# A change to a kernel

A Trainium2 kernel in raw Bass. Each change is traced through the code before it is run; then its result is given, and at the end why.

## The inputs

From the reference program:

~~~python
D_MODEL = 1024
BATCH = 1
SEQ = 256
DEPTH = 1
DEC_BATCH = 1
DEC_SEQ = 1024
PAST_LEN = 256
GRID_W = 64
N_DIR = 2
HG_WIDTH = 512
HG_HEADS = 4
HG_DK = 128
HG_DV = HG_WIDTH // HG_HEADS
HG_CHUNK = 16
LRU_WIDTH = 512
LRU_BLOCKS = 8
LRU_BLOCK = LRU_WIDTH // LRU_BLOCKS
LRU_C = 8.0
CONV_W = 4
CONV_LEFT = 2
D_FF = 4 * D_MODEL
EPS = 1e-6
POS_BASE = 10000.0
HG_QF = N_DIR * HG_HEADS * HG_DK
SPLITS = (HG_QF, 2 * HG_QF, 2 * HG_QF + HG_WIDTH, 2 * HG_QF + 2 * HG_WIDTH,
          2 * HG_QF + 2 * HG_WIDTH + LRU_WIDTH)
IN_COLS = 2 * HG_QF + 2 * HG_WIDTH + 2 * LRU_WIDTH
MIX_WIDTH = HG_WIDTH + LRU_WIDTH
kernel_name = "hybrid_hgrn2_rglru_diffusion_step"
_drawn_inputs = setup_inputs
def setup_inputs(seed: int = 0) -> dict:
    key = jax.random.key(seed)
    ks = jax.random.split(key, 26)
    def nrm(k, shape, s):
        return jax.random.normal(k, shape, jnp.float32) * s
    a8 = jax.random.uniform(ks[20], (DEPTH, N_DIR, LRU_WIDTH), jnp.float32, minval=0.9, maxval=0.999)
    a = a8 ** (1.0 / LRU_C)
    lam = jnp.log(a) - jnp.log1p(-a)
    return {
        'x_prompt': nrm(ks[0], (BATCH, SEQ, D_MODEL), 1.0),
        'x_sample': nrm(ks[1], (DEC_BATCH, DEC_SEQ, D_MODEL), 1.0),
        'c': nrm(ks[2], (DEC_BATCH, D_MODEL), 1.0),
        'state_hgrn': nrm(ks[3], (DEC_BATCH, DEPTH, N_DIR, HG_HEADS, HG_DK, HG_DV), 0.3),
        'state_rglru': nrm(ks[4], (DEC_BATCH, DEPTH, N_DIR, LRU_WIDTH), 0.5),
        'c_ctx': nrm(ks[5], (D_MODEL,), 1.0),
        'w_ada': nrm(ks[6], (DEPTH, D_MODEL, 6 * D_MODEL), 0.5 * D_MODEL ** -0.5),
        'b_ada': nrm(ks[7], (DEPTH, 6 * D_MODEL), 0.02),
        'norm1_gain': 1.0 + nrm(ks[8], (DEPTH, D_MODEL), 0.02),
        'norm2_gain': 1.0 + nrm(ks[9], (DEPTH, D_MODEL), 0.02),
        'w_in': nrm(ks[10], (DEPTH, D_MODEL, IN_COLS), D_MODEL ** -0.5),
        'hg_lb_logits': nrm(ks[11], (DEPTH + 1, N_DIR, HG_HEADS, HG_DK), 0.5),
        'hg_norm_gain': 1.0 + nrm(ks[12], (DEPTH, HG_HEADS, HG_DV), 0.02),
        'conv_w': nrm(ks[13], (DEPTH, CONV_W, LRU_WIDTH), CONV_W ** -0.5),
        'conv_b': nrm(ks[14], (DEPTH, LRU_WIDTH), 0.02),
        'lru_wa': nrm(ks[15], (DEPTH, N_DIR, LRU_BLOCKS, LRU_BLOCK, LRU_BLOCK), LRU_BLOCK ** -0.5),
        'lru_ba': nrm(ks[16], (DEPTH, N_DIR, LRU_WIDTH), 0.02),
        'lru_wx': nrm(ks[17], (DEPTH, N_DIR, LRU_BLOCKS, LRU_BLOCK, LRU_BLOCK), LRU_BLOCK ** -0.5),
        'lru_bx': nrm(ks[18], (DEPTH, N_DIR, LRU_WIDTH), 0.02),
        'lru_lambda': lam,
        'w_out': nrm(ks[21], (DEPTH, MIX_WIDTH, D_MODEL), MIX_WIDTH ** -0.5),
        'w_ff1': nrm(ks[22], (DEPTH, D_MODEL, D_FF), D_MODEL ** -0.5),
        'w_ff2': nrm(ks[23], (DEPTH, D_FF, D_MODEL), D_FF ** -0.5),
        'final_gain': 1.0 + nrm(ks[24], (D_MODEL,), 0.02),
    }
def setup_inputs(seed=0):
    import zlib
    import numpy as np
    out = dict(_drawn_inputs(seed))
    spreads = {}
    factors = {'state_hgrn': 64.0,
     'state_rglru': 3.594,
     'norm1_gain': 3.32,
     'norm2_gain': 18.345,
     'hg_norm_gain': 23.437,
     'lru_ba': 21.96,
     'lru_bx': 8.0,
     'final_gain': 24.529}
    for name, (base, spread) in spreads.items():
        noise = np.random.default_rng([zlib.crc32(name.encode()), seed]).standard_normal(out[name].shape)
        drawn = base * np.exp(spread * noise) if base else spread * noise
        out[name] = __import__('jax').numpy.asarray(drawn.astype(out[name].dtype))
    for name, factor in factors.items():
        out[name] = (out[name] * factor).astype(out[name].dtype)
    return out
~~~

## The kernel

This version passes the check below. Parts that the changes do not touch are left out, as marked.

~~~python
import concourse.bass as bass
from concourse import mybir
from contextlib import ExitStack
F32 = mybir.dt.float32
F32R = mybir.dt.float32r
I32 = mybir.dt.int32
ALU = mybir.AluOpType
ACT = mybir.ActivationFunctionType
P = 128
D_MODEL = 1024
CTX, LAT = 256, 1024
TOKENS = CTX + LAT
GRID_W = 64
KT = D_MODEL // P
IN_BLOCKS, FF_BLOCKS, ADA_BLOCKS = 32, 32, 48
HEADS, DIRS = 4, 2
CHUNKS = TOKENS // P
CTX_CHUNKS = CTX // P
# ... lines 19 to 31 left out
    VEC[_name] = _at
    _at += _n
# ... lines 34 to 40 stand in the diff
AREA = BASE + 3328
class Ctx:
    pass
def ds(at, n=1):
    return bass.ds(at, n)
def peeled(eng, n, body):
    body(0)
    with eng.Fori(1, n) as i:
        body(i)
def first(i):
    return isinstance(i, int) and i == 0
def is_last(h):
    return isinstance(h, int) and h == HEADS - 1
def wait_apart(g, eng, sem, value):
    eng.wait_ge(sem, value)
    eng.wait_ge(g.constants_ready, 1)
# ... lines 57 to 63 left out
        last = nc.tensor.matmul(bank[32 * j:32 * j + 2, 0:n], g.cond_s[:, k, :], tile[:, j * n:(j + 1) * n],
                                start=(k == 0), stop=(k == KT - 1))
# ... lines 66 to 76 left out
def modulation_and_input(nc, g, a):
    ctx = ExitStack()
    with ctx:
        sem = lambda n: ctx.enter_context(nc.semaphore(n))
# ... lines 81 to 90 left out
        x_in = [sem(f"x_in{c}") for c in range(CHUNKS)]
        turned, moved, squared, halved, added, summed = (
            sem(n) for n in ("turned", "moved", "squared", "halved", "added", "summed"))
        rooted, rstd_ready, spread, rstd_all_ready = (
            sem(n) for n in ("rooted", "rstd_ready", "spread", "rstd_all_ready"))
# ... lines 96 to 99 left out
        EARLY_CHUNKS = 6
# ... lines 101 to 160 left out
        def _(pe):
# ... lines 162 to 169 left out
            def sums(c):
                pe.wait_ge(added, c + 1)
                part = int(c >= EARLY_CHUNKS)
# ... lines 173 to 217 left out
        def _(dve):
# ... lines 219 to 222 left out
            def move(c):
# ... lines 224 to 231 left out
                for r in range(2):
                    row = 2 * (c - CTX_CHUNKS) + r
# ... lines 234 to 370 left out
def split_weights(nc, act, dve, i, s, ring):
    if act is not None:
# ... lines 373 to 375 left out
        nc.scalar.activation(ring.hi[:, s, :], ring.raw[:, s, :], ACT.Copy).then_inc(ring.hi_ready[s], 1)
# ... lines 377 to 380 left out
class Ring:
    def __init__(self, nc, name, kb, sem=None, raw_slots=2):
        if sem is not None:
            two = lambda n: [sem(f"{name}{n}{s}") for s in range(2)]
# ... lines 385 to 392 left out
(S_SELF, S_LEVELS, S_HALF32, S_HALF64, S_KEYS, S_ADD, S_ADD2, S_OUT, S_OUT2, S_SUM, S_SPREAD) = (
    0, 1, 6, 7, 8, 9, 10, 11, 12, 13, 14)
# ... lines 395 to 405 left out
LATE_BANKS = (2, 4, 5, 6, 7)
STATE_ORDER = ((0, 0), (1, 0), (0, 1), (1, 2), (0, 2), (1, 1))
class Banks:
# ... lines 409 to 418 stand in the diff
        uses += [("lru", d, ax, b) for d in range(DIRS) for ax in range(2) for b in range(3)]
        self.where, self.count = {}, dict.fromkeys(MIX_BANKS, 0)
        for i, name in enumerate(uses):
# ... lines 422 to 426 left out
    def bank(self, name):
        return self.where[name][0]
    def wait_free(self, eng, h, name):
        b, n = self.where[name]
        eng.wait_ge(self.free[b], h * self.count[b] + n + 1)
    def wait_full(self, eng, h, name):
        b, n = self.where[name]
        eng.wait_ge(self.full[b], h * self.count[b] + n + 1)
    def wait_read(self, eng, h, name):
        b, n = self.where[name]
        eng.wait_ge(self.free[b], h * self.count[b] + n + 2)
    def filled(self, ins, name):
        ins.then_inc(self.full[self.bank(name)], 1)
    def read(self, ins, name):
        ins.then_inc(self.free[self.bank(name)], 1)
# ... lines 442 to 462 left out
class FeedForward:
    SHIFT = slice(CTX, CTX + 2)
    HALF = LAT // 2
# ... lines 466 to 475 left out
    TURN_BANKS = ((1, 2), (5, 6))
# ... lines 477 to 480 left out
    def __init__(self, nc, g, a, sem):
        self.nc, self.g, self.a = nc, g, a
        kb = lambda n: n + 0.125
        both = lambda n, shape, lo, hi: (at(nc, n + "_raw", shape, F32, lo), at(nc, n + "_lo", shape, F32R, lo),
# ... lines 485 to 489 left out
        half = [P, KT // 2, self.HALF]
# ... lines 491 to 516 left out
        self.inverted, self.spread, self.rstd_ready, self.xa = own(
            "inverted", "spread", "rstd_ready", "xa")
# ... lines 519 to 536 left out
        self.read, self.scaled, self.relu, self.made, self.stored = (
            four(n) for n in ("read", "scaled", "relu", "made", "stored"))
# ... lines 539 to 557 left out
    def bank(self, i):
        return self.g.bank[self.BANK_OF[i]]
# ... lines 560 to 786 left out
    def vector_pair(self, dve, p, q, last=False):
# ... lines 788 to 828 left out
    def scalar_pair(self, act, p, q, last=False):
# ... lines 830 to 857 left out
    def sync_pair(self, sp, p, q, last=False):
# ... lines 859 to 944 left out
    def place(self, u, last=False):
# ... lines 946 to 954 left out
    def y_banks(self, i):
        pairs = self.TURN_BANKS if i < 8 else ((3, 4), (7, 0))
# ... lines 957 to 959 left out
        last = self.PAIRS - 1
# ... lines 961 to 1049 left out
    def tensor(self, pe, late_added):
# ... lines 1051 to 1057 left out
        def group(n, tiles, following, last=False, between=lambda u: None):
            for u in range(self.UNITS):
# ... lines 1060 to 1064 left out
                for i, (f, slot, turn) in enumerate(tiles):
# ... lines 1066 to 1068 left out
                    ins = exact_product(nc, self.unit_bank(u)[:, 0:tn], self.down[slot][2][:, cols], self.down[slot][1][:, cols],
# ... lines 1070 to 1085 left out
        def turns(u):
            for i in range(CHUNKS):
                if self.turn_after(i) == u:
                    turn(i)
# ... lines 1090 to 1092 left out
    def vector(self, dve):
# ... lines 1094 to 1141 left out
        def add(n, u, last=False):
# ... lines 1143 to 1165 left out
        def scale(i):
# ... lines 1167 to 1171 left out
            for half in range(2):
                part = slice(half * D_MODEL // 2, (half + 1) * D_MODEL // 2)
                nc.vector.scalar_tensor_tensor(self.y[:, order[i], part], self.y_banks(i)[half][:, :], self.y_rstd[:, i:i + 1],
                                               self.gain[:, part], ALU.mult, ALU.mult).then_inc(self.y_scaled, 1)
# ... lines 1176 to 1189 left out
def small_constants(nc, dve, g, small, done, from_act):
    count = [0]
    def link(ins):
        count[0] += 1
        ins.then_inc(done, 1)
# ... lines 1195 to 1219 left out
def projections_and_mixers(nc, g, a):
    ctx = ExitStack()
    with ctx:
        ctx.enter_context(nc.cleanup_on_exit())
        sem = lambda n: nc.alloc_semaphore("mx_" + n)
        two = lambda n: [sem(f"{n}{s}") for s in range(2)]
        buf = lambda n, shape, kb, dt=F32: at(nc, "mx_" + n, shape, dt, kb + 0.125)
        row = [P, TOKENS]
        norm = FirstNorm(nc, g, sem)
        ring, spilled = g.in_ring, sem("spilled")
        raw_in, lo_ready, used = ring.raw_in, ring.lo_ready, ring.used
# ... lines 1231 to 1239 stand in the diff
        v_tok = buf("v_tok", [P, CHUNKS, P], at_row(8))
        k_tok = [buf("k_tok0", [P, CHUNKS, P], at_row(9)), buf("k_tok1", [P, CHUNKS, P], at_row(10))]
        state = [buf("state0", [P, CHUNKS, P], at_row(11)), buf("state1", [P, CHUNKS, P], at_row(12))]
        lx, lg = buf("lx", row, at_row(13)), buf("lg", row, at_row(14))
        o_sq, o_gain = buf("o_sq", row, at_row(1)), buf("o_gain", row, at_row(3))
        xc = buf("xc", row, at_row(4))
        r = [buf("r0", row, at_row(5)), buf("r1", row, at_row(9))]
        ig = [buf("ig0", row, at_row(8)), buf("ig1", row, at_row(10))]
        dec, sq = buf("dec", row, at_row(11)), buf("sq", row, at_row(12))
        tiles = {T_LX: lx, T_LG: lg, T_V: v, T_GATE: gate, T_Q0: q[0], T_F0: f[0], T_Q1: q[1], T_F1: f[1]}
        diag = buf("diag", [P, CHUNKS, 32], 197)
# ... lines 1251 to 1255 left out
        masks = buf("masks", [P, MASKS, 32], 201.5)
        small = buf("small", [P, 16, 8], 203)
        bias, bias_ready = buf("bias", [P, 2, 2], 203.5), sem("bias_ready")
# ... lines 1259 to 1269 left out
        late_lo = [buf("late_lo0", row, at_row(7), F32R), buf("late_lo1", row, at_row(14), F32R)]
        tile_hi = buf("tile_hi", row, at_row(8), F32R)
        lb, one_lb, neg_lb = (small[:, i, :] for i in range(3))
        ada_in, conditioned, rows_ready, rows_turned, mod_done = (
            two("ada_in"), sem("conditioned"), sem("rows_ready"), sem("rows_turned"), sem("mod_done"))
        amp_ready = sem("amp_ready")
        stored = two("stored")
        unit_full, staged = two("unit_full"), two("staged")
        bk = Banks(sem)
        tile_in = {t: sem(f"tile_in{t}") for t in SPILLED}
        const_in, states_in, lru_w_in = sem("const_in"), sem("states_in"), sem("lru_w_in")
# ... lines 1281 to 1286 stand in the diff
            sem("head_done"), sem("head_stored"), sem("tile_done"), sem("tile_stored"), sem("last_stored"),
            sem("lru_stored"))
        conv, lru_exp, ix_ready, gap_ready, gap_root, u_ready, scanned, lg_ready = (
            sem("conv"), sem("lru_exp"), sem("ix_ready"), sem("gap_ready"), sem("gap_root"), sem("u_ready"),
            sem("scanned"), sem("lg_ready"))
        early_in = [sem(f"early_in{b}") for b in range(3)]
        x_in = two("x_in")
        out_in = [sem(f"out_in{i}") for i in range(3)]
        out_hi_ready, out_lo_ready = sem("out_hi_ready"), sem("out_lo_ready")
        early_full, early_added, late_full, late_added = (
# ... lines 1297 to 1315 stand in the diff
                    if u >= SLOTS - LEAD:
                        with_step(h, u, last, h, u + LEAD - SLOTS)
                    elif first(h):
                        project(h, u, last)
                    else:
                        with_step(h, u, last, h - 1, u + LEAD)
            for h in range(HEADS):
# ... lines 1323 to 1330 stand in the diff
        def _(sp):
            def load_tile(h, t):
# ... lines 1333 to 1346 left out
            def load_x(m):
                sp.dma_start(g.x[:, m, :], g.x_scratch[:, m * TOKENS:(m + 1) * TOKENS]).then_inc(x_in[m % 2], 16)
# ... lines 1349 to 1370 left out
            def project(h, u, last):
                load_tiles(h, u)
                if last and u == 22:
                    for s in range(2):
                        sp.wait_ge(lo_ready[s], IN_BLOCKS // 2)
                    load_x(0)
                    sp.wait_ge(conditioned, IN_BLOCKS - 1)
                    sp.dma_start(out_raw[0][:, :], a["w_out"][0, :, :]).then_inc(out_in[0], 16)
                    sp.wait_ge(head_stored, (HEADS - 1) * 32)
                    sp.wait_ge(tile_stored, (HEADS - 1) * 32)
                if last and u in (22, 23):
                    sp.wait_ge(unit_full[u - 22], IN_BLOCKS)
                    load_early(u - 22)
                j = u // 3
                if u % 3 == 0 and not (first(h) and j == 0):
                    if j + 1 < PER_HEAD:
                        load_modulation(h, j + 1)
                    elif not last:
                        load_modulation(h + 1, 0)
                if u % 3 == 1:
                    if first(h) and j == 0:
                        pass
                    elif j + 2 < PER_HEAD:
                        load_weights(h, j + 2)
                    elif not last:
                        load_weights(h + 1, j + 2 - PER_HEAD)
            def mix(h, step):
                if step == 5:
# ... lines 1399 to 1407 left out
                    for ax, w in enumerate(("lru_wa", "lru_wx")):
                        for half in range(2):
                            part = slice(64 * half, 64 * half + 64)
# ... lines 1411 to 1470 left out
        def _(act):
# ... lines 1472 to 1483 left out
            def project(h, u, last):
# ... lines 1485 to 1508 left out
                if b == 0:
                    nc.scalar.activation(bias[:, s, :], g.bank[unit_bank(h, u)][:, CTX:CTX + 2], ACT.Copy).then_inc(bias_ready, 1)
# ... lines 1511 to 1524 left out
                if u == 14:
                    if first(h):
                        act.wait_ge(small_dve, SMALL_STEPS)
                    for d in range(DIRS):
                        act.wait_ge(tile_in[(T_F0, T_F1)[d]], h * 16 + 16)
                        nc.scalar.activation(f[d][:, :], f[d][:, :], ACT.Sigmoid).then_inc(sig_ready, 1)
                if last and u == 22:
                    act.wait_ge(stored[0], HEADS * 32)
                    out_weights(0)
                if u == 18:
                    act.wait_ge(tile_in[T_GATE], h * 16 + 16)
                    nc.scalar.activation(gate[:, :], gate[:, :], ACT.Silu).then_inc(gate_ready, 1)
# ... lines 1537 to 1548 stand in the diff
                        rows, cols = slice(32 * j, 32 * j + 32), slice(32 * (j ^ 1), 32 * (j ^ 1) + 32)
                        ins = nc.scalar.activation(
                            scores[rows, :, cols], g.bank[bk.bank(("half32",))][rows, 0:CHUNKS * 32].rearrange(
                                "p (c t) -> p c t", t=32), ACT.Copy)
                    bk.read(ins, ("half32",))
                if step == S_HALF64:
                    for part in range(2):
                        bk.wait_full(act, h, ("half64", part))
                        for j in range(2):
                            rows, cols = slice(64 * j, 64 * j + 64), slice(64 * (1 - j), 64 * (1 - j) + 64)
                            ins = nc.scalar.activation(
                                scores[rows, 5 * part:5 * part + 5, cols],
# ... lines 1561 to 1567 stand in the diff
                    ins.then_inc(placed, 1)
                if step == S_KEYS:
                    for d, n in STATE_ORDER:
                        c0, kc = GROUPS[n]
                        to_sbuf(h, ("kt", d, n), flat(k_tok[d], c0, kc), kc * P)
# ... lines 1573 to 1594 left out
                if step == S_GATES:
                    act.wait_ge(head_done, h + 1)
                    nc.scalar.activation(late_hi[0][:, :], gate[:, :], ACT.Copy).then_inc(late_hi_ready, 1)
                if step in (S_GATES + 1, S_GATES + 4):
                    d = (step - S_GATES) // 4
                    if d:
                        act.wait_ge(scanned, h * 7 + 2)
# ... lines 1602 to 1620 left out
            def out_weights(m):
                i = out_slot(m)
                act.wait_ge(out_in[i], (m + 1) // 2 * 16 if m else 16)
                nc.scalar.activation(out_hi[i][:, :], out_raw[i][:, :], ACT.Copy).then_inc(out_hi_ready, 1)
            def out(step):
# ... lines 1626 to 1633 left out
                if step == S_LATE_WEIGHTS:
                    act.wait_ge(late_in, 32)
                    nc.scalar.activation(late_w_hi[:, :, :, :], late_raw[:, :, :, :], ACT.Copy
                                         ).then_inc(late_w_hi_ready, 1)
            norm.scalar(act)
            turns(act, project, mix, out)
            for s in range(2):
                act.wait_ge(stored[s], HEADS * 32)
        @block.tensor
# ... lines 1643 to 1649 stand in the diff
                if not (first(h) and u < 6):
                    if b == 0:
                        pe.wait_ge(lo_ready[s], i + 1)
                    if b == 2:
                        pe.wait_ge(staged[s], i * 3 + 1)
                    elif s == 1:
                        pe.wait_ge(staged[0], i * 3 + b + 2)
# ... lines 1657 to 1670 stand in the diff
                    modulation(h, j)
            def modulation(h, j):
# ... lines 1673 to 1676 left out
            def turn_rows(h):
                pe.wait_ge(rows_ready, h * 4 + 4)
                for b in range(2):
# ... lines 1680 to 1706 stand in the diff
                    for n, (c0, kc) in enumerate(GROUPS):
                        transpose(h, ("vt", n), v, c0, kc)
                if step == S_SELF:
                    bk.wait_free(pe, h, ("diag",))
                    pe.wait_ge(q_ready, h * 2 + 2)
                    pe.wait_ge(kf_ready, h * 4 + 4)
                    for c in range(CHUNKS):
                        for j in range(4):
                            for d in range(DIRS):
                                ins = nc.tensor.matmul(
                                    g.bank[bk.bank(("diag",))][32 * j:32 * j + 32, c * 32:(c + 1) * 32],
# ... lines 1718 to 1727 stand in the diff
                            ins = nc.tensor.matmul(g.bank[bk.bank(("half32",))][32 * j:32 * j + 32, c * 32:(c + 1) * 32],
                                                   blocks(k[d], c, 32, j), blocks(q[d], c, 32, j ^ 1),
# ... lines 1730 to 1736 stand in the diff
                        for c in range(5):
                            for d in range(DIRS):
                                ins = nc.tensor.matmul(g.bank[bk.bank(name)][64 * d:64 * d + 64, c * 64:(c + 1) * 64],
                                                       blocks(k[d], 5 * part + c, 64, d),
                                                       blocks(q[d], 5 * part + c, 64, 1 - d), start=True, stop=True)
                        bk.filled(ins, name)
                if step == S_KEYS:
                    pe.wait_ge(qk_ready, h * QK_N + QK_N)
                    for d, n in STATE_ORDER:
                        transpose(h, ("kt", d, n), k[d], *GROUPS[n])
                if step in (S_ADD, S_ADD2):
                    for d, n in (STATE_ORDER[:4], STATE_ORDER[4:])[step - S_ADD]:
                        c0, kc = GROUPS[n]
                        name = ("ds", d, n)
                        bk.wait_read(pe, h, ("kt", d, n))
                        bk.wait_free(pe, h, name)
                        for c in range(kc):
                            ins = nc.tensor.matmul(g.bank[bk.bank(name)][:, c * P:(c + 1) * P], k_tok[d][:, c0 + c, :],
                                                   v_tok[:, c0 + c, :], start=True, stop=True)
                        bk.filled(ins, name)
                if step in (S_OUT, S_OUT2):
                    pe.wait_ge(placed, h + 1)
                    pe.wait_ge(states_in, h * 32 + 32)
                    for n in ((0,), (1, 2))[step - S_OUT]:
# ... lines 1761 to 1764 left out
                        for c in range(kc):
# ... lines 1766 to 1769 left out
                            ins = nc.tensor.matmul(out, state[1][:, c0 + c, :], q[1][:, at_c], start=False, stop=True)
# ... lines 1771 to 1787 left out
            def out(step):
                for u in early_units(step):
# ... lines 1790 to 1800 left out
                    for i, k in enumerate(EARLY):
                        ins = exact_product(nc, g.bank[u % 2][:, 0:n], out_hi[i_out][:, k * P:(k + 1) * P],
                                            out_lo[i_out][:, k * P:(k + 1) * P], early_block(early_hi, b)[:, i, :],
                                            early_block(early_lo, b)[:, i, :], i == 0, i == 5)
                    ins.then_inc(early_full, 1)
                    if u == 0:
# ... lines 1807 to 1813 stand in the diff
                j, b = divmod(u, 3)
                if b == 0 and not (last and j == PER_HEAD - 1) and not (first(h) and j < 2):
                    split_weights(nc, None, dve, h * (PER_HEAD // 2) + (j + 1) // 2, 1 - j % 2, ring)
                if first(h) and u == 0:
                    split_weights(nc, None, dve, 1, 0, ring)
                if first(h) and u == S_SMALL:
                    small_constants(nc, dve, g, small, small_dve, small_act)
                if u == 1 and not first(h):
                    modulation_columns(h - 1)
                if last and u == 23:
                    out_weights(0)
                if u in (15, 18):
                    if not first(h):
                        if u == 15:
                            dve.wait_ge(ix_ready, h * 2)
                        else:
                            dve.wait_ge(tile_done, h)
                    for d in ((0,), (1,))[u // 18]:
                        at_h = ds(h + 4 * d)
                        dve.wait_ge(sig_ready, h * 2 + d + 1)
                        nc.vector.tensor_scalar(k[d][:, :], f[d][:, :], neg_lb[:, at_h], one_lb[:, at_h],
                                                ALU.mult, ALU.add).then_inc(kf_ready, 1)
                        nc.vector.tensor_scalar(f[d][:, :], f[d][:, :], one_lb[:, at_h], lb[:, at_h],
                                                ALU.mult, ALU.add).then_inc(kf_ready, 1)
            def modulation_columns(h):
                dve.wait_ge(rows_turned, h + 1)
                modulation_add(nc, g, g.bank[2], REST, 16 + h * PER_HEAD, 2).then_inc(mod_done, 1)
# ... lines 1841 to 1867 stand in the diff
                    bk.wait_full(dve, h, name)
                    if n:
# ... lines 1870 to 1872 left out
                    for i, (c, into) in enumerate(todo):
# ... lines 1874 to 1876 left out
                        ins = nc.vector.scalar_tensor_tensor(
                            last_state[d][:, :] if into is None else state[d][:, into, :], state[d][:, c, :],
# ... lines 1879 to 1882 left out
                        else:
                            ins.then_inc(state_step, 1)
# ... lines 1885 to 1889 left out
            def convolve(h, taps):
                for tap in taps:
                    if tap == CONV_LEFT:
                        nc.vector.tensor_scalar(xc[:, :], lx[:, :], g.v("conv_w", h + 4 * tap), g.v("conv_b", h),
                                                ALU.mult, ALU.add).then_inc(conv, 1)
# ... lines 1895 to 1902 left out
            def scan(h, d):
                dve.wait_ge(gap_root, h * 2 + d + 1)
                dve.wait_ge(ix_ready, h * 2 + d + 1)
                nc.vector.tensor_tensor(ig[d][:, :], ig[d][:, :], sq[:, :], ALU.mult).then_inc(u_ready, 1)
                dve.wait_ge(u_ready, h * 2 + d + 1)
                for t0, tn, c in SEGS:
                    view = lambda t: t[:, t0:t0 + tn] if d == 0 else t[:, t0:t0 + tn][:, ::-1]
                    nc.vector.tensor_tensor_scan(view(r[d]), view(dec), view(ig[d]),
                                                 g.v("h0", h + 4 * d) if c else 0.0, ALU.mult, ALU.add
                                                 ).then_inc(scanned, 1)
            def mix(h, step):
                if step == S_SELF:
                    bk.wait_full(dve, h, ("diag",))
                    for d in range(DIRS):
                        dve.wait_ge(kf_ready, h * 4 + 2 * d + 2)
                        nc.vector.tensor_tensor(q[d][:, :], q[d][:, :], f[d][:, :], ALU.mult).then_inc(qk_ready, 1)
# ... lines 1919 to 1921 left out
                    if not first(h):
                        dve.wait_ge(scanned, h * 7)
                    nc.vector.memset(state[0][:, 0, :], 0.0).then_inc(states_zero, 1)
                    nc.vector.memset(state[1][:, CTX_CHUNKS - 1, :], 0.0).then_inc(states_zero, 1)
                if S_LEVELS <= step < S_LEVELS + LEVELS:
                    one_level(h, step - S_LEVELS)
                if step == S_KEYS:
                    nc.vector.tensor_copy(head_vecs[:, 0:4], g.vecs[:, VEC["ba"]:VEC["ba"] + 16].rearrange(
                        "p (n t) -> p n t", t=HEADS)[:, :, ds(h)].rearrange("p n a -> p (n a)")).then_inc(vecs_ready, 1)
                    nc.vector.tensor_copy(head_vecs[:, 4:5], g.v("hg_gain", h)).then_inc(vecs_ready, 1)
                    nc.vector.tensor_copy(head_vecs[:, 5:9], small[:, 3:5, :].rearrange(
                        "p n (d t) -> p (n d) t", t=HEADS)[:, :, ds(h)].rearrange("p n a -> p (n a)")
# ... lines 1934 to 1940 stand in the diff
                if step == S_OUT:
                    wait_evicted(dve, h, T_LX)
# ... lines 1943 to 1945 left out
                if step == S_SPREAD:
# ... lines 1947 to 1950 left out
                    for n, (t0, tn) in enumerate(TOK_BLOCKS):
                        bk.wait_read(dve, h, ("out", n))
                        dve.wait_ge(rstd_ready, h * 6 + n + 1)
                        nc.vector.tensor_tensor(o_gain[:, t0:t0 + tn], o_gain[:, t0:t0 + tn], root[:, t0:t0 + tn],
                                                ALU.mult).then_inc(rstd_ready, 1)
                    dve.wait_ge(rstd_ready, h * 6 + 6)
                    nc.vector.tensor_tensor(gate[:, :], o_gain[:, :], gate[:, :], ALU.mult).then_inc(head_done, 1)
# ... lines 1958 to 1961 left out
                if step in (S_GATES + 1, S_GATES + 3):
# ... lines 1963 to 1965 left out
                    nc.vector.tensor_tensor(ig[d][:, :], ig[d][:, :], xc[:, :], ALU.mult).then_inc(ix_ready, 1)
# ... lines 1967 to 1973 left out
                if step == S_GATES + 5:
                    scan(h, 1)
                    dve.wait_ge(scanned, h * 7 + 4)
                    for d, t in ((0, CTX - 1), (1, 0)):
                        nc.vector.tensor_copy(new_lru[:, ds(h + 4 * d)], r[d][:, t:t + 1]).then_inc(scanned, 1)
                if step == S_GATES + 6:
                    dve.wait_ge(scanned, h * 7 + 6)
                    nc.vector.tensor_tensor(r[0][:, :], r[0][:, :], r[1][:, :], ALU.add).then_inc(scanned, 1)
                    dve.wait_ge(scanned, h * 7 + 7)
                    dve.wait_ge(lg_ready, h + 1)
                    nc.vector.tensor_tensor(lg[:, :], r[0][:, :], lg[:, :], ALU.mult).then_inc(tile_done, 1)
# ... lines 1985 to 1999 left out
            def out(step):
                if step == LEAD + 1:
                    modulation_columns(HEADS - 1)
                    dve.wait_ge(mod_done, HEADS)
                    nc.vector.scalar_tensor_tensor(g.amp2[:, :, :], g.mod[:, 32:40, :], 1.0,
                                                   g.v("norm2", 0, 8).unsqueeze(2).broadcast_to([P, 8, 2]),
                                                   ALU.add, ALU.mult).then_inc(amp_ready, 1)
# ... lines 2007 to 2031 left out
def rest_of_projection_and_feed_forward(nc, g, a, late):
    ctx = ExitStack()
    with ctx:
        sem = lambda n: ctx.enter_context(nc.semaphore("ff_" + n))
# ... lines 2036 to 2050 left out
        def _(pe):
            for u in range(OUT_UNITS):
# ... lines 2053 to 2056 left out
                for j in range(2):
                    ins = exact_product(nc, g.bank[LATE_BANKS[u % len(LATE_BANKS)]][:, 0:n], late_w_hi[:, m, j, :],
                                        late_w_lo[:, m, j, :], late_hi[j][:, t0:t0 + n], late_lo[j][:, t0:t0 + n],
                                        j == 0, j == 1)
                ins.then_inc(late_full, 1)
# ... lines 2062 to 2065 left out
        def _(dve):
            for u in range(OUT_UNITS):
# ... lines 2068 to 2071 left out
                nc.vector.scalar_tensor_tensor(xs, g.bank[LATE_BANKS[u % len(LATE_BANKS)]][:, 0:n], g.m(16 + m, int(b > 0)), xs,
                                               ALU.mult, ALU.add).then_inc(late_added, 1)
# ... lines 2074 to 2077 left out
def backbone_step(nc, a):
    g = Ctx()
    low = [BASE]
    def const(name, shape, dtype=F32):
        size = 4
# ... lines 2083 to 2113 left out
    with ctx:
        g.constants_ready = ctx.enter_context(nc.semaphore("constants_ready"))
        g.bank = [ctx.enter_context(nc.psum_tensor(f"bank{b}", [P, 512], F32)) for b in range(8)]
        sem = lambda n: ctx.enter_context(nc.semaphore(n))
# ... lines 2118 to 2120 left out
def shape_constants():
    import numpy as np
    key, query = np.arange(P)[:, None] % 32, np.arange(32)[None, :]
    masks = [key == query]
    for level in range(MASKED):
# ... lines 2126 to 2132 stand in the diff
    def table(n):
        angle = np.arange(n, dtype=np.float32)[:, None] * omega
        both = np.concatenate([np.sin(angle), np.cos(angle)], 1)
        return both.reshape(n, 4, P).transpose(2, 1, 0).reshape(P, 4 * n)
    pos = np.concatenate([table(LAT // GRID_W), table(GRID_W)], 1).astype(np.float32)
    return {"ident": np.eye(P, dtype=np.float32), "masks": np.ascontiguousarray(masks), "pos": np.ascontiguousarray(pos)}
# ... lines 2139 to 2174 left out
~~~

## The check

Each version is built for the chip and then run in the instruction-level simulator with its race detector on. The run must end, and the outputs must be finite and agree with the reference within bounds. A version can fail by a data race, a semaphore race, a deadlock, NaN or inf, wrong values, a read of memory that it has not written, or a refusal by the build. The simulator fills memory that was never written with NaN and refuses most reads of bytes that still belong to an earlier tile.

## Change 1, to the kernel above

~~~diff
--- before.py
+++ after.py
@@ -34,7 +34,7 @@
 NVEC = _at
 LEVELS = 7
 MASKED = 5
-MASKS = 1 + DIRS * MASKED
+MASKS = 1 + MASKED
 POS_COLS = 4 * (LAT // GRID_W) + 4 * GRID_W
 KB = 1024
 BASE = 16512
@@ -409,10 +409,9 @@
     def __init__(self, sem):
         uses = [("diag",)]
         for l in range(MASKED):
-            uses += [("level", l, 0)]
             if l + S_LEVELS == S_TURN:
                 uses += [("vt", n) for n in range(3)]
-            uses += [("level", l, 1)]
+            uses += [("level", l)]
         uses += [("half32",), ("half64", 0), ("half64", 1)]
         uses += [("kt", d, n) for d, n in STATE_ORDER] + [("ds", d, n) for d, n in STATE_ORDER]
         uses += [("out", n) for n in range(3)] + [("sum", n) for n in range(3)]
@@ -1231,9 +1230,14 @@
         stage = buf("stage", [P, 2, TOKENS], 104)
         ada_raw = buf("ada_raw", [P, 2, D_MODEL], 114)
         at_row = lambda i: 122 + 5 * i
-        q = [buf("q0", row, at_row(0)), buf("q1", row, at_row(2))]
+        q = [buf("q0", row, at_row(2)), buf("q1", row, at_row(0))]
         f = [buf("f0", row, at_row(1)), buf("f1", row, at_row(3))]
         k = [buf("k0", row, at_row(4)), buf("k1", row, at_row(5))]
+        mixed_rows = buf("qfk", [P, 6, TOKENS], at_row(0))
+        ROW_Q1, ROW_F0, ROW_Q0, ROW_F1, ROW_K0, ROW_K1 = range(6)
+        def in_rows(row, column, *dims):
+            return bass.AP(mixed_rows, row * TOKENS + column, [[6 * TOKENS, P]] + [list(d) for d in dims])
+        k_mixed = buf("k_mixed", row, at_row(9))
         v = buf("v", row, at_row(6))
         scores = buf("scores", [P, CHUNKS, P], at_row(6))
         gate = buf("gate", row, at_row(7))
@@ -1281,6 +1285,7 @@
         zeroed, states_zero, small_act, small_dve = sem("zeroed"), sem("states_zero"), sem("small_act"), sem("small_dve")
         sig_ready, q_ready, gate_ready = sem("sig_ready"), sem("q_ready"), sem("gate_ready")
         kf_ready, qk_ready, tot_ready, placed = sem("kf_ready"), sem("qk_ready"), sem("tot_ready"), sem("placed")
+        mixed_ready = sem("mixed_ready")
         state_step, squared, rstd_ready, vecs_ready = (
             sem("state_step"), sem("squared"), sem("rstd_ready"), sem("vecs_ready"))
         head_done, head_stored, tile_done, tile_stored, last_stored, lru_stored = (
@@ -1297,19 +1302,16 @@
             sem("early_full"), sem("early_added"), sem("late_full"), sem("late_added"))
         late_in, late_w_hi_ready, late_w_lo_ready, late_hi_ready, late_lo_ready = (
             sem("late_in"), sem("late_w_hi_ready"), sem("late_w_lo_ready"), sem("late_hi_ready"), sem("late_lo_ready"))
-        QK_N = 2 + LEVELS * DIRS * 2
+        QK_N = 2 + LEVELS * DIRS
         def spills(h, t):
             return (h * 2 + SPILLED[t]) * 16
         def wait_evicted(eng, h, t):
             eng.wait_ge(staged[t % 2], (h * (PER_HEAD // 2) + t // 2) * 3 + 3)
-        def qk_count(level, d):
-            return 1 + d if level == 0 else 2 + (2 * (level - 1) + d) * 2 + 2
-        def turns(eng, project, mix, out, half=None):
+        def qk_count(level):
+            return 2 + DIRS * level
+        def turns(eng, project, mix, out):
             def with_step(h, u, last, h_mix, step):
-                if half is None:
-                    project(h, u, last)
-                else:
-                    project(h, u, last, lambda: half(h_mix, step))
+                project(h, u, last)
                 mix(h_mix, step)
             def turn(h, last):
                 for u in range(SLOTS):
@@ -1323,8 +1325,6 @@
                 turn(h, is_last(h))
             for step in range(LEAD, SLOTS):
                 out(step)
-                if half is not None:
-                    half(HEADS - 1, step)
                 mix(HEADS - 1, step)
         block = ctx.enter_context(nc.Block())
         @block.sync
@@ -1537,12 +1537,27 @@
                     for d in range(DIRS):
                         wait_evicted(act, h, (T_Q0, T_Q1)[d])
                         nc.scalar.activation(q[d][:, :], q[d][:, :], ACT.Silu).then_inc(q_ready, 1)
+            def mix_keys(h, level):
+                size = 2 ** level
+                half = [(2 * size, TOKENS // (2 * size)), (1, size)]
+                nc.scalar.activation(bass.AP(k_mixed, 0, [[TOKENS, P], [size, 2]] + [list(d) for d in half]),
+                                     in_rows(ROW_K0, 0, ((ROW_K1 - ROW_K0) * TOKENS + size, 2), *half), ACT.Copy
+                                     ).then_inc(mixed_ready, 1)
             def mix(h, step):
+                if step == S_SELF:
+                    act.wait_ge(kf_ready, h * 4 + 4)
+                    if not first(h):
+                        act.wait_ge(scanned, h * 7)
+                    mix_keys(h, 0)
                 if step == S_TURN:
                     if not first(h):
                         act.wait_ge(tile_stored, h * 32)
                     for n, (c0, kc) in enumerate(GROUPS):
                         to_sbuf(h, ("vt", n), flat(v_tok, c0, kc), kc * P)
+                if S_LEVELS <= step < S_LEVELS + MASKED - 1:
+                    level = step - S_LEVELS
+                    act.wait_ge(qk_ready, h * QK_N + qk_count(level) + 1)
+                    mix_keys(h, level + 1)
                 if step == S_HALF32:
                     bk.wait_full(act, h, ("half32",))
                     for j in range(4):
@@ -1561,7 +1576,7 @@
                                 g.bank[bk.bank(("half64", part))][rows, 0:320].rearrange("p (c t) -> p c t", t=64),
                                 ACT.Copy)
                         bk.read(ins, ("half64", part))
-                    bk.wait_read(act, h, ("level", MASKED - 1, 1))
+                    bk.wait_read(act, h, ("level", MASKED - 1))
                     for j in range(4):
                         rows = slice(32 * j, 32 * j + 32)
                         ins = nc.scalar.activation(scores[rows, :, rows], diag[rows, :, :], ACT.Copy)
@@ -1643,7 +1658,7 @@
         def _(pe):
             def blocks(tensor, c, size, j):
                 return tensor[:, c * P + size * j:c * P + size * j + size]
-            def project(h, u, last, between=lambda: None):
+            def project(h, u, last):
                 j, b = divmod(u, 3)
                 s, i = j % 2, h * (PER_HEAD // 2) + j // 2
                 t0, n = TOK_BLOCKS[b]
@@ -1657,14 +1672,10 @@
                     elif not first(i):
                         pe.wait_ge(staged[1], (i - 1) * 3 + b + 2)
                     for kt in range(KT):
-                        if kt == KT // 2:
-                            between()
                         ins = exact_product(nc, g.bank[u % 2][:, 0:(CTX + 2, 512, 512)[b]], ring.hi[:, s, kt * P:(kt + 1) * P],
                                             ring.lo[:, s, kt * P:(kt + 1) * P], norm.moving(g.h_hi, kt, b),
                                             norm.moving(g.h_lo, kt, b), kt == 0, kt == KT - 1)
                     ins.then_inc(used[s] if b == 2 else unit_full[b], 1)
-                else:
-                    between()
                 if u == 0 and not first(h):
                     turn_rows(h - 1)
                 if b == 2 and not (first(h) and j == 0):
@@ -1680,27 +1691,24 @@
                     last = nc.tensor.transpose(g.bank[2][:, REST + b * P:REST + (b + 1) * P],
                                                g.mod_rows[:, b * P:(b + 1) * P], g.ident[:, :])
                 last.then_inc(rows_turned, 1)
-            def square_scores(h, name):
-                d = name[2]
-                for c in range(CHUNKS):
-                    for j in range(4):
-                        ins = nc.tensor.matmul(g.bank[bk.bank(name)][32 * j:32 * j + 32, c * 32:(c + 1) * 32],
-                                               blocks(k[d], c, 32, j), blocks(q[d], c, 32, j), start=True, stop=True)
-                bk.filled(ins, name)
             def transpose(h, name, src, c0, kc):
                 bk.wait_free(pe, h, name)
                 for c in range(kc):
                     ins = nc.tensor.transpose(g.bank[bk.bank(name)][:, c * P:(c + 1) * P],
                                               src[:, (c0 + c) * P:(c0 + c + 1) * P], g.ident[:, :])
                 bk.filled(ins, name)
-            def level_scores(h, level, d):
-                name = ("level", level, d)
+            def level_scores(h, level):
+                name, size = ("level", level), 2 ** level
                 bk.wait_free(pe, h, name)
-                pe.wait_ge(qk_ready, h * QK_N + qk_count(level, d))
-                square_scores(h, name)
-            def half_mix(h, step):
-                if S_LEVELS <= step < S_LEVELS + MASKED:
-                    level_scores(h, step - S_LEVELS, 0)
+                pe.wait_ge(mixed_ready, h * MASKED + level + 1)
+                pe.wait_ge(qk_ready, h * QK_N + qk_count(level))
+                for c in range(CHUNKS):
+                    for j in range(4):
+                        queries = in_rows(ROW_Q1, c * P + 32 * j, (2 * size, 16 // size),
+                                          ((ROW_Q0 - ROW_Q1) * TOKENS + size, 2), (1, size))
+                        ins = nc.tensor.matmul(g.bank[bk.bank(name)][32 * j:32 * j + 32, c * 32:(c + 1) * 32],
+                                               blocks(k_mixed, c, 32, j), queries, start=True, stop=True)
+                bk.filled(ins, name)
             def mix(h, step):
                 if step == S_TURN:
                     wait_evicted(pe, h, T_V)
@@ -1718,10 +1726,10 @@
                                     blocks(k[d], c, 32, j), blocks(q[d], c, 32, j), start=(d == 0), stop=(d == 1))
                     bk.filled(ins, ("diag",))
                 if S_LEVELS <= step < S_LEVELS + MASKED:
-                    level_scores(h, step - S_LEVELS, 1)
+                    level_scores(h, step - S_LEVELS)
                 if step == S_HALF32:
                     bk.wait_free(pe, h, ("half32",))
-                    pe.wait_ge(qk_ready, h * QK_N + qk_count(MASKED, 1))
+                    pe.wait_ge(qk_ready, h * QK_N + qk_count(MASKED))
                     for c in range(CHUNKS):
                         for j in range(4):
                             d = j % 2
@@ -1730,7 +1738,7 @@
                                                    start=True, stop=True)
                     bk.filled(ins, ("half32",))
                 if step == S_HALF64:
-                    pe.wait_ge(qk_ready, h * QK_N + qk_count(MASKED + 1, 1))
+                    pe.wait_ge(qk_ready, h * QK_N + qk_count(MASKED + 1))
                     for part in range(2):
                         name = ("half64", part)
                         bk.wait_free(pe, h, name)
@@ -1807,7 +1815,7 @@
                         turn_rows(HEADS - 1)
             norm.first_products(pe, FIRST_BANKS, lambda s, b: used[s] if b == 0 else unit_full[(0, 0, 1)[b]])
             modulation(0, 0)
-            turns(pe, project, mix, out, half_mix)
+            turns(pe, project, mix, out)
         @block.vector
         def _(dve):
             def project(h, u, last):
@@ -1841,27 +1849,27 @@
             def one_level(h, level):
                 size = 2 ** level
                 pairs = TOKENS // (2 * size)
-                for d in range(DIRS):
-                    for name in ([("level", level, d)], [("half32",)], [("half64", 0), ("half64", 1)]
-                                 )[max(0, level - MASKED + 1)]:
-                        bk.wait_full(dve, h, name)
-                    totals = f[d][:, :].rearrange("p (n two s) -> p n two s", two=2, s=size)
-                    if level:
-                        dve.wait_ge(tot_ready, h * 14 + 2 * (level - 1) + d + 1)
-                    for t, half in ((q[d], 1 - d), (k[d], d)):
-                        part = t[:, :].rearrange("p (n two b) -> p n two b", two=2, b=size)[:, :, half, :]
-                        nc.vector.tensor_tensor(part, part, totals[:, :, 1 - half, 0:1].broadcast_to([P, pairs, size]),
-                                                ALU.mult).then_inc(qk_ready, 1)
-                    dve.wait_ge(qk_ready, h * QK_N + qk_count(level + 1, d))
-                    if level < MASKED:
-                        bk.wait_read(dve, h, ("level", level, 0) if d else ("level", level - 1, 1) if level else ("diag",))
-                    nc.vector.tensor_tensor(totals[:, :, 0, 0], totals[:, :, 0, 0], totals[:, :, 1, 0], ALU.mult
-                                            ).then_inc(tot_ready, 1)
-                    if level < MASKED:
-                        name, mask = ("level", level, d), 1 + 2 * level + d
-                        bk.read(nc.vector.copy_predicated(
-                            diag[:, :, :], masks[:, mask:mask + 1, :].bitcast(I32).broadcast_to([P, CHUNKS, 32]),
-                            g.bank[bk.bank(name)][:, 0:CHUNKS * 32].rearrange("p (c t) -> p c t", t=32)), name)
+                for name in ([("level", level)], [("half32",)], [("half64", 0), ("half64", 1)])[max(0, level - MASKED + 1)]:
+                    bk.wait_full(dve, h, name)
+                if level:
+                    dve.wait_ge(tot_ready, h * LEVELS + level)
+                half = [(2 * size, pairs), (1, size)]
+                keys = in_rows(ROW_K0, 0, ((ROW_K1 - ROW_K0) * TOKENS + size, 2), *half)
+                queries = in_rows(ROW_Q1, 0, ((ROW_Q0 - ROW_Q1) * TOKENS + size, 2), *half)
+                spread = [(2 * size, pairs), (0, size)]
+                key_totals = in_rows(ROW_F0, size, ((ROW_F1 - ROW_F0) * TOKENS - size, 2), *spread)
+                query_totals = in_rows(ROW_F1, size, ((ROW_F0 - ROW_F1) * TOKENS - size, 2), *spread)
+                nc.vector.tensor_tensor(keys, keys, key_totals, ALU.mult).then_inc(qk_ready, 1)
+                nc.vector.tensor_tensor(queries, queries, query_totals, ALU.mult).then_inc(qk_ready, 1)
+                dve.wait_ge(qk_ready, h * QK_N + qk_count(level + 1))
+                both = lambda column: in_rows(ROW_F0, column, ((ROW_F1 - ROW_F0) * TOKENS, DIRS), (2 * size, pairs))
+                nc.vector.tensor_tensor(both(0), both(0), both(size), ALU.mult).then_inc(tot_ready, 1)
+                if level < MASKED:
+                    name, mask = ("level", level), 1 + level
+                    bk.wait_read(dve, h, ("level", level - 1) if level else ("diag",))
+                    bk.read(nc.vector.copy_predicated(
+                        diag[:, :, :], masks[:, mask:mask + 1, :].bitcast(I32).broadcast_to([P, CHUNKS, 32]),
+                        g.bank[bk.bank(name)][:, 0:CHUNKS * 32].rearrange("p (c t) -> p c t", t=32)), name)
             def states(h, order):
                 for d, n in order:
                     name = ("ds", d, n)
@@ -1934,7 +1942,7 @@
                                           ).then_inc(vecs_ready, 1)
                 if step == S_ADD:
                     dve.wait_ge(states_in, h * 32 + 32)
-                    dve.wait_ge(tot_ready, h * 14 + 14)
+                    dve.wait_ge(tot_ready, h * LEVELS + LEVELS)
                     states(h, STATE_ORDER[:4])
                 if step == S_ADD2:
                     states(h, STATE_ORDER[4:])
@@ -2126,7 +2134,7 @@
         size = 2 ** level
         same = key // (2 * size) == query // (2 * size)
         key_right, query_right = key // size % 2 == 1, query // size % 2 == 1
-        masks += [same & ~key_right & query_right, same & key_right & ~query_right]
+        masks += [same & (key_right != query_right)]
     masks = np.stack(masks, 1).astype(np.float32)
     quarter = D_MODEL // 4
     omega = (1.0 / (np.float32(10000.0) ** (np.arange(quarter, dtype=np.float32) / np.float32(quarter)))).astype(np.float32)
~~~

### Trace

1. Hunks in order.
- `MASKS` goes from 11 to 6.
- `Banks.uses` holds one `("level", l)` per level; at `S_TURN` it is placed after the `vt` uses.
- q0 and q1 swap to rows 2 and 0. New names are `mixed_rows` over `at_row(0..5)`, `in_rows`, and `k_mixed` at `at_row(9)`.
- New semaphore `mixed_ready`.
- `QK_N` goes from 30 to 16, `qk_count(level) = 2 + 2*level`, and `half` leaves `turns`.
- ScalarE gains `mix_keys`, called at `S_SELF` (level 0) and at steps 1 to 4 (levels 1 to 4). Its `wait_read` of the last level is renamed.
- TensorE loses `between`, `square_scores` and `half_mix`. `level_scores` multiplies `k_mixed` by a strided `queries`. The half32 and half64 waits use the new count.
- VectorE `one_level` handles both directions per instruction, and `tot_ready` counts 7 per head.
- The masks of each level are merged.

2. Layout. Rows are 5 KiB apart, which is 1280 fp32. `mixed_rows` rows 0 to 5 are q1, f0, q0, f1, k0, k1, matching the `ROW_` names. `k_mixed` shares row 9 with `k_tok[0]` and `r[1]`, so no space is added. Dim 0 of `in_rows` steps 7680, one full tensor row, as the Trainium skill page "SBUF — State Buffer" requires. The largest later step is 2560 + 64 = 2624, which fits 16 bits. Each operand has a partition dim and three free dims at most. At level 0 `key_totals` has steps 2559, 2, 0 from 1281; its last element is 1281 + 2559 + 1278 = 5118, inside row 3.

3. Values. Old code scaled `k[d]` half d and `q[d]` half 1-d by the other half's total.
- `keys` are k0 left and k1 right. `key_totals` are f0 at column `size` and f1 at column 0. These agree with the old code.
- `queries` are q1 left and q0 right. `query_totals` are f1 at `size`, then 3840 + size - 2560 - size = 1280, which is f0 column 0. These agree too.
- `k_mixed` takes k0 left at offset 0 and k1 right at offset `size`.
- The matmul's moving pattern orders pair, half, element, giving 32 columns in natural order. Left key with right query is k0·q0, right key with left query is k1·q1, and same-half products are dropped by the merged mask.

4. `qk_ready` per head: 2 at `S_SELF`, then 2 per level, 16 in all. Level l's keys bring the count to 2l+3 and its queries to 2l+4. VectorE waits for `qk_count(level + 1)` = 2l+4 before overwriting totals, so both readers have finished. TensorE half32 waits for 12, the end of level 4; half64 waits for 14; `S_KEYS` waits for 16. `tot_ready` gets one increment per level: level 3 of head 1 waits for 10, and `S_ADD` of head 3 waits for 28, both reachable.

5. Level 0 on TensorE now waits for `qk_ready` ≥ 2, covering both q·f products. Those run after `bk.wait_full(dve, h, ("diag",))`, so the diag matmuls have read q first.

6. Does `mix_keys` read keys that are complete? Level 0 waits for `kf_ready, h * 4 + 4`. Level l+1 waits for `qk_count(level) + 1` = 2l+3, the increment of level l's keys instruction. All increments come from VectorE. The level-0 keys instruction sits behind `wait_full(("level", 0))`, which needs `qk_ready` ≥ 2, so count 3 can only come from it. At later levels the previous queries finished at the 2l+2 wait. Could the queries of level l reach 2l+3 first? The Trainium skill page "TensorE: Matmul & The Clock Gate" gives VectorE a strict FIFO queue; both instructions are of equal size on one datapath. The wait at 2l+3 splits two adjacent increments of one engine, as `kf_ready, h * 4 + 2 * d + 2` does.

7. Does VectorE overwrite keys while ScalarE reads them? Level l's keys write waits for `full` of `("level", l)`. TensorE fills that bank only after `mixed_ready, h * MASKED + level + 1`, the completion of `mix_keys(l)`. For level 5 the wait is half32, and the last copy was level 4. The queries instruction running beside `mix_keys(l+1)` touches rows 0 to 3, while the copy reads rows 4 and 5.

8. Does `mix_keys(l+1)` overwrite `k_mixed` while TensorE reads level l? The chain is matmuls of level l, then `full`, then the VectorE keys write, then `qk_ready` 2l+3, then the copy. The chain orders it.

9. Row 9 across uses.
- `mix_keys(h, 0)` against head h-1's `r[1]`: the last reader is the `r[0] + r[1]` add, which brings `scanned` to 7 per head. `act.wait_ge(scanned, h * 7)` covers it. The `new_lru` copies are increments 5 and 6, waited for before the add.
- Is this a deadlock? With the turn order, `mix(h, 0)` follows all steps of head h-1 on each queue. VectorE's `S_GATES + 6` needs `lg_ready`, and VectorE's own `scanned, h * 7` wait at `S_SELF` fixes that step as earlier. The `lg_ready` increment is left out.
- `k_tok[0]` written at `S_KEYS`: its transposes follow `qk_ready` 16, which follows the level-4 bank being full, so `k_mixed` reads have ended.
- Head h-1's `k_tok` reads precede the `r[1]` writes. For head 0, any earlier occupant of row 9 is declared in left-out lines.

10. Same-engine hazards on VectorE. Level l+1's keys write follows the 2l+4 wait. Its totals read follows `tot_ready`. At level 0, f is complete through `kf_ready` waits at `S_SELF`. Consecutive `copy_predicated` writes to `diag` are ordered by `wait_read` of the previous level, or of `("diag",)`. ScalarE's final `diag` read waits on `("level", 4)`.

11. Bank order and deadlock. At `S_TURN` TensorE runs the `vt` transposes and then the level, matching the new `uses` order. ScalarE runs `to_sbuf` for `vt` before waiting on `qk_ready`, so the `vt` banks are released first. At step 0 ScalarE waits only on `kf_ready`, issued by VectorE at u = 15 and 18 and needing `sig_ready` from u = 14. The q wait in TensorE's `S_SELF` already places that step after u = 18. At step l ScalarE waits on VectorE step l, which waits on TensorE step l, which waits on ScalarE step l-1; no cycle forms. The rotation lines and `MIX_BANKS` are left out. The use count drops by 5, and the counts are derived from `uses`. Removing `between` drops only level waits, which `level_scores` retains.

12. Weighing. No printed line gives a fault. Counts, layouts and masks agree. The riskiest new access is the `mix_keys` write into row 9, closed across heads by `act.wait_ge(scanned, h * 7)` and within a head by `act.wait_ge(qk_ready, h * QK_N + qk_count(level) + 1)`. Remaining doubt lies in the bank rotation and the three-dim moving operand. The forecast is a pass.

Verdict before the run: it passes the check (chance of passing: 77 in 100).

### Result

The version read memory that it had not written, or went out of bounds.

~~~text
RuntimeError: Attempt to read data for sbuf tensor mx_qfk_497 (id: 52) accessed memory that's potentially conflicting with
  - mx_k0_495 (line 76, 
~~~

## Trying a fix

The message says that a read through `mx_qfk` (`mixed_rows`) met bytes belonging to `mx_k0`; it is cut inside the first entry of its list. `k[0]` and row 4 of `mixed_rows` are separate tensors at one address, 122 + 20 KiB. VectorE writes `k[d][:, :]` in `project` through `mx_k0` and `mx_k1`. At `S_SELF`, `mix_keys(h, 0)` reads them through `in_rows(ROW_K0, ...)`. Waiting on `kf_ready` orders the accesses but does not change the owner. The added `mixed_rows` buffer set this off. The q and f operands of `one_level` and `level_scores` have the same slip. The repair must give rows 0 to 5 one owner: views of `mixed_rows` cover every load, write and read, including any through `tiles`. `k_mixed` already uses one tensor.

~~~diff
--- before.py
+++ after.py
@@ -1231,9 +1231,9 @@
         ada_raw = buf("ada_raw", [P, 2, D_MODEL], 114)
         at_row = lambda i: 122 + 5 * i
-        q = [buf("q0", row, at_row(2)), buf("q1", row, at_row(0))]
-        f = [buf("f0", row, at_row(1)), buf("f1", row, at_row(3))]
-        k = [buf("k0", row, at_row(4)), buf("k1", row, at_row(5))]
         mixed_rows = buf("qfk", [P, 6, TOKENS], at_row(0))
         ROW_Q1, ROW_F0, ROW_Q0, ROW_F1, ROW_K0, ROW_K1 = range(6)
+        q = [mixed_rows[:, ROW_Q0, :], mixed_rows[:, ROW_Q1, :]]
+        f = [mixed_rows[:, ROW_F0, :], mixed_rows[:, ROW_F1, :]]
+        k = [mixed_rows[:, ROW_K0, :], mixed_rows[:, ROW_K1, :]]
         def in_rows(row, column, *dims):
             return bass.AP(mixed_rows, row * TOKENS + column, [[6 * TOKENS, P]] + [list(d) for d in dims])
~~~

Every q, f and k access now names `mx_qfk`, so the strided reads find bytes of their own tensor. Addresses, counts and space stay the same. Slicing a view again is already done with `lb` and `neg_lb`. The new risks are a left-out line that needs a tensor rather than a view, and ownership when `o_sq`, `o_gain`, `xc` or `r[0]` takes one row of the larger tensor. A hidden race at row 9 is also possible. A pass is more likely than not. Chance of passing: 77 in 100.

The patched version passed the check.

The run confirms that one owner for q, f and k satisfies the check; `o_sq`, `o_gain`, `xc` and `r[0]` still have their own tensors over four of those rows, so not every use of rows 0 to 5 needed the same owner. It was not run on a chip. Addresses, waits and instructions are unchanged, so the patch only quiets the ownership check. It gives up no overlap and no part of the change. Two corrections: `buf` adds 0.125 KiB, so "122 + 20 KiB" should be 142.125 KiB, and `level_scores` takes q but no f operand through `in_rows`. The message names no instruction, so the named reader is an inference.

## Why change 1 failed

The deciding rule comes from the statement of the check, not from a skill page: the simulator refuses most reads of bytes that still belong to an earlier tile, here the tensor `mx_k0`. Before the change, the printed uses of q, f and k wrote and read each row through its own tensor.

The code indicates that only the checker objects: the bytes are the same, and `act.wait_ge(kf_ready, h * 4 + 4)` orders the read after the write. Not run on a chip.

The trace in hindsight. Step 2 took matching addresses as sufficient. Step 6 asked "Does `mix_keys` read keys that are complete?" and closed on semaphore counts, which settle timing only. No step asked under which tensor name those bytes were written before their first read through `mixed_rows`. Step 12's "No printed line gives a fault" is therefore false.

Step 11's "At step 0 ScalarE waits only on `kf_ready`" is also false after head 0, where `act.wait_ge(scanned, h * 7)` follows, as step 9 says; it has no part in this failure.

The counts in steps 2 and 4 (7680, 2624, 5118, 16, 10, 28) hold on recount. The wait at 2l+3 in step 6 is safe where the increment of the queries is ordered after that of the keys. The patched version leaves that wait untouched, and the simulator pass settles nothing about it on the chip.

To carry over. When a change declares a wider tensor over the addresses of existing ones to reach them with one access pattern, check under which tensor name the bytes were last written before the first read through the new name. A semaphore wait and matching offsets do not satisfy the simulator's ownership check.
